# A change to a kernel

A Trainium2 kernel in raw Bass. Each change is traced through the code before it is run; then its result is given, and at the end why.

## The inputs

From the reference program:

~~~python
D_MODEL = 1024
BATCH = 1
SEQ = 128
DEPTH = 1
DEC_BATCH = 1
DEC_SEQ = 1024
PAST_LEN = 128
GRID_W = 64
D_MIX = D_MODEL
D_POOL = D_MIX // 2
POOL_WINDOWS = (2, 4, 8, 16)
POOL_GROUP = D_POOL // len(POOL_WINDOWS)
D_SSM = D_MIX - D_POOL
SSM_P = 16
SSM_G = D_SSM // SSM_P
SSM_N = 64
D_FF = 4 * D_MODEL
EPS = 1e-6
kernel_name = "hybrid_pool_s5_dit_prefix_step"
F32 = jnp.float32
_drawn_inputs = setup_inputs
def setup_inputs(seed: int = 0) -> dict:
    key = jax.random.key(seed)
    ks = iter(jax.random.split(key, 40))
    def nrm(shape, scale):
        return jax.random.normal(next(ks), shape, F32) * scale
    n_idx = jnp.arange(SSM_N, dtype=F32)
    return {
        "x_prompt": nrm((BATCH, SEQ, D_MODEL), 1.0),
        "x_sample": nrm((DEC_BATCH, DEC_SEQ, D_MODEL), 1.0),
        "state_ssm": nrm((DEC_BATCH, DEPTH, 2, SSM_G, SSM_N, 2), 0.3),
        "c": nrm((DEC_BATCH, D_MODEL), 1.0),
        "c_ctx": nrm((D_MODEL,), 1.0),
        "norm_mix": 1.0 + nrm((DEPTH, D_MODEL), 0.02),
        "norm_mlp": 1.0 + nrm((DEPTH, D_MODEL), 0.02),
        "w_ada": nrm((DEPTH, D_MODEL, 6 * D_MODEL), 0.5 * D_MODEL ** -0.5),
        "b_ada": nrm((DEPTH, 6 * D_MODEL), 0.02),
        "w_in": nrm((DEPTH, D_MODEL, D_MIX), D_MODEL ** -0.5),
        "w_out": nrm((DEPTH, D_MIX, D_MODEL), D_MIX ** -0.5),
        "pool_w": nrm((DEPTH, len(POOL_WINDOWS), POOL_GROUP, POOL_GROUP), POOL_GROUP ** -0.5),
        "pool_scale": 1.0 + nrm((DEPTH, D_POOL), 0.1),
        "ssm_a_re": -0.5 + nrm((DEPTH, 2, SSM_G, SSM_N), 0.01),
        "ssm_a_im": math.pi * n_idx + nrm((DEPTH, 2, SSM_G, SSM_N), 0.01),
        "ssm_log_dt": jax.random.uniform(next(ks), (DEPTH, 2, SSM_G), F32,
                                         math.log(1e-3), math.log(1e-1)),
        "ssm_b_re": nrm((DEPTH, 2, SSM_G, SSM_N, SSM_P), (0.5 / SSM_P) ** 0.5),
        "ssm_b_im": nrm((DEPTH, 2, SSM_G, SSM_N, SSM_P), (0.5 / SSM_P) ** 0.5),
        "ssm_c_re": nrm((DEPTH, 2, SSM_G, SSM_P, SSM_N), (0.5 / SSM_N) ** 0.5),
        "ssm_c_im": nrm((DEPTH, 2, SSM_G, SSM_P, SSM_N), (0.5 / SSM_N) ** 0.5),
        "ssm_d": nrm((DEPTH, SSM_G, SSM_P), 1.0),
        "ssm_w_glu": nrm((DEPTH, D_SSM, D_SSM), D_SSM ** -0.5),
        "w_mlp1": nrm((DEPTH, D_MODEL, D_FF), D_MODEL ** -0.5),
        "w_mlp2": nrm((DEPTH, D_FF, D_MODEL), D_FF ** -0.5),
        "norm_out": 1.0 + nrm((D_MODEL,), 0.02),
    }
def setup_inputs(seed=0):
    import zlib
    import numpy as np
    out = dict(_drawn_inputs(seed))
    spreads = {}
    factors = {'state_ssm': 4.738,
     'norm_mix': 3.119,
     'norm_mlp': 6.582,
     'pool_scale': 2.874,
     'ssm_a_re': 4.353,
     'ssm_c_re': 5.579,
     'ssm_c_im': 5.411,
     'norm_out': 2.856}
    for name, (base, spread) in spreads.items():
        noise = np.random.default_rng([zlib.crc32(name.encode()), seed]).standard_normal(out[name].shape)
        drawn = base * np.exp(spread * noise) if base else spread * noise
        out[name] = __import__('jax').numpy.asarray(drawn.astype(out[name].dtype))
    for name, factor in factors.items():
        out[name] = (out[name] * factor).astype(out[name].dtype)
    return out
~~~

## The kernel

This version passes the check below. Parts that the changes do not touch are left out, as marked.

~~~python
import concourse.bass as bass
from concourse import mybir
F32 = mybir.dt.float32
F32R = mybir.dt.float32r
ALU = mybir.AluOpType
ACT = mybir.ActivationFunctionType
P = 128
D = 1024
KB = D // P
LAT, CTX = 1024, 128
T = LAT + CTX
TT = T // P
TG = 384
NG = T // TG
L = 8
CL, CC = LAT // L, CTX // L
CH = CL + CC
NR, NK = 16, CH // 16
KL = CL // 16
G, N, SP = 32, 64, 16
# ... lines 21 to 32 left out
GB = G // 2
# ... lines 34 to 42 left out
KBYTE = 1024
RESERVED = 16 * KBYTE + 128
def build(nc, x_prompt, x_sample, state_ssm, c, c_ctx, norm_mix, norm_mlp, w_ada, b_ada, w_in, w_out, pool_w,
          pool_scale, ssm_a_re, ssm_a_im, ssm_log_dt, ssm_b_re, ssm_b_im, ssm_c_re, ssm_c_im, ssm_d,
          ssm_w_glu, w_mlp1, w_mlp2, norm_out, inv_count, y_prompt, y_sample, new_state):
    V, S, PE, GP = nc.vector, nc.scalar, nc.tensor, nc.gpsimd
    def at(name, shape, offset, dt=F32):
        return nc.alloc_sbuf_tensor_at(name, list(shape), dt, offset=offset)
    R_X, R_W, R_RAW, R_A, R_U, R_P, R_S, R_C = (RESERVED + k * 512 for k in (0, 144, 208, 240, 304, 340, 376, 395))
    XH = at("x_hi", [P, KB, T], R_X, F32R)
    XL = at("x_lo", [P, KB, T], R_X + 36 * KBYTE, F32R)
    WH = [at(f"w_hi{i}", [P, 1024], R_W + i * 8 * KBYTE, F32R) for i in range(4)]
    WL = [at(f"w_lo{i}", [P, 1024], R_W + i * 8 * KBYTE + 4 * KBYTE, F32R) for i in range(4)]
    RAW = [at(f"raw{i}", [P, 1024], R_RAW + i * 4 * KBYTE) for i in range(4)]
    XS = [at(f"x_tile{i}", [P, D], R_W + (16 + 4 * i) * KBYTE if i < 2 else R_A + 4 * (i - 1) * KBYTE) for i in range(TT)]
# ... lines 58 to 91 left out
    ADA = [at(f"ada_cols{i}", [P, 2, KB], R_C + 9728 + 64 * i) for i in range(4)]
    COL = at("vector_cols", [P, 36], R_C + 9984)
# ... lines 94 to 101 left out
    H = [at("states_a", [P, G, NR, NK], R_P), at("states_b", [P, G, NR, NK], R_X + 18 * KBYTE)]
    E = [at("block_sums_a", [P, G, NK], R_S + 7680), at("block_sums_b", [P, G, NK], R_X + 72448)]
    FIN = at("ctx_final", [P, Q], R_C + 9472)
    CA = [at("from_state_a", [P, 2, GB, P], R_X), at("from_state_b", [P, 2, GB, P], R_W)]
# ... lines 106 to 109 left out
    Y = [at(f"y_chunks{i}", [P, GB, CH], R_U + i * 9216) for i in range(2)]
# ... lines 111 to 119 left out
    POOL = at("pool_in", [P, 4, T], R_A + 14336)
    PB = [at(f"sums{i}", [P, PADDED], R_X + 8960 * i) for i in range(2)]
# ... lines 122 to 124 left out
    PWS = at("pool_w_sb", [P, 4, P], R_X + 36 * KBYTE + 15872)
    INV = at("inv_count_b", [P, T], R_S + 4608)
    ACC = at("acc", [P, TT, D], R_U)
    YR = at("y_rows", [P, 4, T], R_U)
# ... lines 129 to 148 left out
    XT = [at("x_again0", [P, D], R_S + 4608), at("x_again1", [P, D], R_S)]
    BANK = [nc.alloc_psum_tensor(f"bank{i}", [P, 512], F32) for i in range(8)]
    def scratch(name, shape):
        return nc.dram_tensor(name, shape, F32, kind="Internal").ap()
    UD, YD = scratch("u_rows", (512, T)), scratch("ssm_rows", (512, T))
    GD = scratch("gates", (2, 2, D))
    names = ["raw0", "raw1", "raw2", "raw3", "ada_used", "w_hi", "w_split", "mm_act", "mm_dve", "ev_act",
# ... lines 156 to 158 left out
             "st_in", "str_ready", "h0_ready", "in_mm", "in_ev", "in_part", "ud_w0", "ud_w1", "ud_w2", "ud_w3", "u_in0", "u_in1", "u_in2", "u_in3",
             "wbt", "wbt_first", "wbt_mm", "wb_ready", "st_mm", "st_part", "st_act", "st_dve", "cs_in", "c_mm", "c_ready", "dd_in", "dd_ready",
             "pad_zero", "rz_zero", "pad_act", "pad_read", "inv_in", "inv_read", "pooled", "pw_in", "map_mm", "map_ev",
             "ca_ready", "kk_mm", "kk_ready", "loc_in0", "loc_in1", "filled", "cx_h", "y_mm", "y_ev", "yd_w0", "yd_w1", "yd_g", "yr0", "yr1", "yr2",
             "row2", "cols2", "gates_w", "acts", "part_ev", "gated", "xt_in0", "xt_in1", "xc_in", "root_inv", "gb_in", "y_split_hi", "y_split", "so", "so_hi",
             "mix_hi", "mix_pool", "mix_ready", "acc", "f_ready", "fin_mm", "fin_ready", "fin_out", "no_in",
             "w2_gated", "gated_ctx", "y_final", "out_w", "tabs", "ada0", "sqr"]
    sem = {n: nc.alloc_semaphore(n) for n in names}
    s = type("Sems", (), sem)
    x_in = [s.xt0, s.xt1, s.xt2, s.xt3, s.xt4, s.xt5, s.xt6, s.xt7, s.xt8]
# ... lines 169 to 192 left out
        i = (2, 3, 0, 1)[w - W_OUT2] if w < W_OUT1 else (w - W1) % 4
        return WH[i], WL[i]
    ada_v = w_ada[0].rearrange("(k p) n -> p k n", p=P)
# ... lines 196 to 205 stand in the diff
        if g == NG - 1:
            return YH[:], YL[:]
        cols = slice((g + 1) * TG, (g + 2) * TG)
        return XH[:, 4:KB, cols], XL[:, 4:KB, cols]
# ... lines 210 to 216 left out
    pad_ctx = PAD0[:, FLAT_CTX:FLAT_CTX + CTX]
    def halves(st):
        return (1, 0) if st == 0 else (1 << (st - 1), 1 << (st - 1))
    block = nc.Block()
# ... lines 221 to 226 stand in the diff
            m = n - 4
            if m < 0:
                return
            if m < FIRST_IN:
                sp.wait_ge(s.ada_used, m + 1)
            elif m < FIRST_ADA2:
                sp.wait_ge(s.w_split, m - FIRST_IN + 1)
            elif m < FIRST_GLU:
                sp.wait_ge(s.ada_used, N_ADA0 + m - FIRST_ADA2 + 1)
            else:
                sp.wait_ge(s.w_split, W_GLU + m - FIRST_GLU + 1)
        def load(n, dst, src):
            free(n)
            sp.dma_start(dst, src).then_inc(raw_in[n % 4], 16)
        def load_ada(n, part, k):
            load(n, RAW[n % 4][:], ada_v[:, k, part * D:(part + 1) * D])
        def load_ada_unit(u):
# ... lines 244 to 247 left out
            else:
                load(n, RAW[n % 4][0:1, :], b_ada[:, part * D:(part + 1) * D])
# ... lines 250 to 252 left out
        def load_u(b, h):
            sp.wait_ge(uds[2 * b + h], 16)
            ud = UD[(2 * b + h) * P:(2 * b + h + 1) * P, :].rearrange("(g p) t -> p g t", p=SP)
            for j in range(L):
                sp.dma_start(U[b][j * SP:(j + 1) * SP, 8 * h:8 * h + 8, :], ud[:, :, j * CH:(j + 1) * CH]).then_inc(u_in[b][h], 16)
        for i, (v, n) in enumerate(((c[0], 8), (c_ctx, 8), (norm_mix[0], 8), (norm_mlp[0], 8), (pool_scale[0], 4))):
            sp.dma_start(VEC[8 * i:8 * i + n, :], v.rearrange("(k p) -> k p", p=P)).then_inc(s.vec_in, 16)
        sp.dma_start(ST[:].rearrange("q n r -> q (n r)"), state_ssm[0, 0].rearrange("d g n r -> (d g) (n r)")).then_inc(s.st_in, 16)
# ... lines 261 to 270 left out
            load_ada_unit(u)
        def load_rows(first, row0, i):
            n = first + i
# ... lines 274 to 280 stand in the diff
                  .then_inc(yd_w[b], 16)
        yds = YD.rearrange("(k p) (j c) -> p k j c", p=P, c=CH)
        def load_y(b, g):
            q = (s.yr0, s.yr1, s.yr2)[g]
            for k in range(2 * b, 2 * b + 2):
                dst = YR[:, k, :]
                if g < 2:
                    sp.dma_start(lat_j3(dst[:, g * TG:(g + 1) * TG]), yds[:, k, 3 * g:3 * g + 3, 0:CL]).then_inc(q, 16)
                else:
                    sp.dma_start(lat_j3(dst[:, 2 * TG:LAT]), yds[:, k, 6:8, 0:CL]).then_inc(q, 16)
                    sp.dma_start(dst[:, LAT:T].rearrange("p (j c) -> p j c", c=CC), yds[:, k, :, CL:CH]).then_inc(q, 16)
# ... lines 292 to 298 left out
        sp.wait_ge(yd_w[0], 16 * 2 * L)
        sp.wait_ge(s.y_mm, 8)
        for g in range(NG):
# ... lines 302 to 304 left out
        sp.wait_ge(yd_w[1], 16 * L)
        sp.wait_ge(s.yd_g, 16 * L)
        sp.wait_ge(s.y_mm, 16)
        for g in range(NG):
# ... lines 309 to 311 left out
        sp.wait_ge(s.fin_ready, 1)
        sp.dma_start(new_state[0, 0].rearrange("d g n r -> (d g) (n r)"), STO[:].rearrange("q n r -> q (n r)")).then_inc(s.fin_out, 16)
        for i in range(N_HALF):
            load_rows(FIRST_OUT1, 0, i)
        def load_mlp(i, f0, col):
            n = FIRST_MLP + i
            if i < 2:
                dst, src = RAW[n % 4][:].rearrange("p (k f) -> p k f", k=4), w1_v[:, 4 * i:4 * i + 4, col]
            else:
                dst, src = RAW[n % 4][:], w_mlp2[0, f0, :]
            sp.dma_start(dst, src).then_inc(raw_in[n % 4], 16)
        for i in range(4):
# ... lines 324 to 331 stand in the diff
                load_mlp(i, bass.ds(ch * FC + (i - 2) * P, P) if i >= 2 else None, bass.ds(ch * FC, FC))
        for n, t in enumerate(FINAL_ORDER):
            sp.wait_ge(s.y_final, n + 1)
# ... lines 335 to 343 stand in the diff
        GP.memset(ID[:], 0.0).then_inc(s.id_zero, 1)
        gp.wait_ge(s.id_zero, 1)
        GP.affine_select(out=ID[:], in_=ID[:], compare_op=ALU.not_equal, fill=1.0, base=0, pattern=[[-1, P]],
                         channel_multiplier=1).then_inc(s.id_ready, 1)
        gp.wait_ge(s.id_ready, 1)
        GP.memset(SGN[0:N, :], -1.0).then_inc(s.sgn_ready, 1)
        gp.wait_ge(s.sgn_ready, 1)
        GP.memset(SGN[N:P, :], 1.0).then_inc(s.sgn_ready, 1)
        gp.wait_ge(s.sgn_ready, 2)
        GP.memset(ONE[:], 1.0).then_inc(s.sgn_ready, 1)
        for t in range(TT):
            if t:
                gp.wait_ge(s.ada_used, t)
# ... lines 357 to 364 stand in the diff
            gp.wait_ge(s.dd_in, 16)
            GP.tensor_tensor(DD[:], DD[:], ID[0:SP, 0:SP].unsqueeze(1).to_broadcast([SP, G, SP]), ALU.mult).then_inc(s.dd_ready, 1)
        gp.wait_ge(s.st_mm, 16)
        for k, src in enumerate((ssm_c_re, ssm_c_im, ssm_c_re)):
            gp.dma_start(CS[:, :, k, :], src[0].rearrange("d (b g) p n -> (g p) (d b) n", g=8)).then_inc(s.cs_in, 16)
        gp.wait_ge(s.in_mm, 24)
        gp.dma_start(PWS[:], pool_w[0].rearrange("i c d -> c i d")).then_inc(s.pw_in, 16)
# ... lines 372 to 378 left out
        def load_counts(gi):
            if gi:
                gp.wait_ge(s.inv_read, gi)
                gp.wait_ge(s.inv_in, 16 * gi)
            gp.dma_start(INV[:], inv_count[gi].partition_broadcast(P)).then_inc(s.inv_in, 16)
# ... lines 384 to 392 left out
        gp.wait_ge(s.gates_w, 16 * 4)
        load_counts(0)
        yd = YD.rearrange("(g p) t -> p g t", p=SP)
# ... lines 396 to 402 stand in the diff
                  .then_inc(s.yd_g, 16)
        gp.wait_ge(s.cx_h, 2)
        gp.wait_ge(s.y_mm, 16)
        gp.wait_ge(s.y_split, 2 * NG)
# ... lines 407 to 410 left out
        def load_again(t):
            gp.dma_start(XT[t % 2][:], xs_v[:, t, :]).then_inc(xt_in[t % 2], 16)
        gp.wait_ge(s.inv_read, 4)
        load_again(0)
        gp.wait_ge(s.mix_ready, 12)
        load_again(1)
        for t in range(TT):
# ... lines 418 to 424 stand in the diff
                GP.tensor_tensor(ACC[:, t, half], ACC[:, t, half], XT[t % 2][:, half], ALU.add).then_inc(s.acc, 1)
            if t + 2 < L:
                gp.wait_ge(s.acc, 2 * t + 2)
# ... lines 428 to 431 left out
        with gp.Fori(0, NFC - 1) as ch:
            for i in range(18):
                gp.wait_ge(s.ev_dve, ch * 18 + (ADDED + i + 1))
                gp.wait_ge(s.acc, ch * 18 + (ADDED + i))
                a = ACC[:, i // 2, (i % 2) * 512:(i % 2) * 512 + 512]
                GP.tensor_tensor(a, a, BT[i % 4][:], ALU.add).then_inc(s.acc, 1)
    @block.scalar
    def _(act):
# ... lines 440 to 442 left out
        for k, src in enumerate((ssm_b_re, ssm_b_im, ssm_b_re)):
            act.dma_start(BRW[:, k].rearrange("q n p -> q (n p)"), src[0].rearrange("d g n p -> (d g) (n p)")).then_inc(s.b_in, 16)
        for k in range(2):
            part = PARTS[k]
            act.dma_start(BIAS0[:, k * D:(k + 1) * D], b_ada[:, part * D:(part + 1) * D]).then_inc(s.bias0_in, 16)
        act.wait_ge(s.col_ready, 1)
        S.activation(COL[:, 0:16], COL[:, 0:16], ACT.Silu).then_inc(s.silu_done, 1)
# ... lines 450 to 455 left out
        S.activation(SH[:], RT[:], ACT.Sin, scale=0.5).then_inc(s.tab_sin, 1)
        for i in range(4):
            act.wait_ge(s.b_mm, i + 1)
            h = i % 2
            S.activation((BX if i < 2 else BY)[:, :, 8 * h:8 * h + 8].rearrange("n q p -> n p q"),
                         BANK[4 + i][:].rearrange("n (p q) -> n p q", p=8), ACT.Copy).then_inc(s.b_out, 1)
        def stats(t, src, dump, base):
            S.activation(dump, src, ACT.Square, accum_out=STAT[0][:, t:t + 1]).then_inc(s.sq, 1)
            act.wait_ge(s.sq, base + t + 1)
            S.activation(STAT[1][:, t:t + 1], STAT[0][:, t:t + 1], ACT.Sqrt, bias=EPSB[:], scale=1.0 / D).then_inc(s.root, 1)
        def affine(t, ht, ada, base):
# ... lines 467 to 471 left out
            for k in range(4, KB):
                S.activation(ht[t % len(ht)][:, k, :], turn_banks(t)[1][:, (k - 4) * P:(k - 3) * P], ACT.Identity,
                             scale=ADA[ada][:, cond, k:k + 1], bias=ADA[ada + 1][:, cond, k:k + 1]).then_inc(s.aff_a, 1)
        def round_hi(t, ht, base):
            act.wait_ge(s.aff_a, 4 * (base + t + 1))
            act.wait_ge(s.aff_d, 4 * (base + t + 1))
            S.activation(XH[:, :, t * P:(t + 1) * P], ht[t % len(ht)][:], ACT.Copy).then_inc(s.h_hi, 1)
        def split_hi(w, n):
# ... lines 480 to 489 left out
            elif w < W1:
                act.wait_ge(s.mm_act, A_STRAIGHT)
                if w > W_OUT1:
                    act.wait_ge(s.mix_pool, 3)
                    act.wait_ge(s.map_mm, 12)
            else:
                act.wait_ge(s.mm_dve, 18)
# ... lines 497 to 503 stand in the diff
            for hf in range(2):
                act.wait_ge(s.ada_mm, part + 1)
                if n_row:
                    act.wait_ge(s.ada_cols, n_row)
                S.activation(ROW0[:], BANK[2 * part + hf][0:2, :], ACT.Copy).then_inc(s.row_ready, 1)
# ... lines 509 to 518 left out
        def turned_wb(k):
            b, d, i = k // 8, k // 4 % 2, k % 4
            act.wait_ge(s.wbt_mm, k + 1)
            S.activation(WB[b][:, d, 4 * i:4 * i + 4, :].rearrange("p q c -> p (q c)"), BANK[4 + k % 4][:], ACT.Copy)\
             .then_inc(s.wb_ready, 1)
        def project(a):
            i, g = IN_SEQ[a]
            act.wait_ge(s.in_mm, a + 1)
            src = BANK[a % 4][:, 0:TG]
            if a == 0:
                act.wait_ge(s.tabs, 4)
                act.wait_ge(s.pe_small, 3)
            if i < 4:
# ... lines 532 to 558 stand in the diff
            S.activation(E[b][:, q:q + 2, :], edge, ACT.Copy).then_inc(s.st_act, 1)
        def c_out(b):
            act.wait_ge(s.c_mm, b + 1)
            src = BANK[6 + b % 2]
            S.activation(C1[:, 8 * b:8 * b + 8, :].rearrange("p q c -> p (q c)"), src[:, 0:P], ACT.Copy, scale=CSG[:])\
             .then_inc(s.c_ready, 1)
            S.activation(C2[:, 8 * b:8 * b + 8, :].rearrange("p q c -> p (q c)"), src[:, P:2 * P], ACT.Copy, scale=-1.0)\
             .then_inc(s.c_ready, 1)
        for a in range(NG * N_IN):
# ... lines 568 to 571 left out
            if g == NG - 1 and i + 2 < N_IN:
# ... lines 573 to 582 left out
        def pad(gi):
            if gi == 0:
                act.wait_ge(s.pad_zero, 1)
                act.wait_ge(s.in_part, 8)
                act.wait_ge(s.in_ev, 24)
            else:
                act.wait_ge(s.pad_read, gi)
            S.activation(pad_rows, POOL[:, gi, 0:LAT].rearrange("p (r c) -> p r c", c=GW), ACT.Copy).then_inc(s.pad_act, 1)
            S.activation(pad_ctx, POOL[:, gi, LAT:T], ACT.Copy).then_inc(s.pad_act, 1)
        n_half = [0]
        def ada_row(part, hf):
# ... lines 594 to 603 left out
            for i in range(2):
                S.activation(row[:, 256 * i:256 * i + 256], BANK[4 + part % 2][64 * hf + 32 * i:64 * hf + 32 * i + 2, 0:256], ACT.Copy)\
# ... lines 606 to 609 left out
        def ada_col(part, hf):
            act.wait_ge(s.cols2, 2 * (part - 3) + hf + 1)
            cols = BANK[4 + part % 2][:, 256 + 8 * hf:264 + 8 * hf].rearrange("p (k a) -> p a k", a=2)
            S.activation(ADA[3 if part == 3 else 2][:, :, 4 * hf:4 * hf + 4], cols, ACT.Copy).then_inc(s.acts, 1)
        def kernels_out(b, i):
            act.wait_ge(s.kk_mm, 8 * b + i + 1)
            if b == 1 and i in (0, 4):
                act.wait_ge(s.in_mm, 24)
            S.activation(KK[b][i // 4][:, 2 * (i % 4):2 * (i % 4) + 2].rearrange("p g e c -> p (g e c)"), BANK[6 + i % 2][0:SP, 0:480], ACT.Copy)\
# ... lines 619 to 639 stand in the diff
            kernels_out(0, i)
        ada_row(3, 0)
        kernels_out(0, 6)
# ... lines 643 to 669 left out
        def y_hi(b):
# ... lines 671 to 673 left out
            for g, q in enumerate((s.yr0, s.yr1, s.yr2)):
                act.wait_ge(q, 16 * (4 if g == 2 else 2) * (b + 1))
                S.activation(y_split(g)[0][:, 2 * b:2 * b + 2], YR[:, 2 * b:2 * b + 2, g * TG:(g + 1) * TG], ACT.Copy)\
# ... lines 677 to 685 left out
        for g in range(NG):
            for m in range(4):
# ... lines 688 to 690 left out
                S.activation(SZ[a % 2][:], BANK[a % 4][:, 0:TG], ACT.Sigmoid).then_inc(s.ev_act, 1)
                a += 1
        act.wait_ge(s.so, 12)
        for o_ in range(18):
            act.wait_ge(s.mm_dve, o_ + 1)
            S.activation(ACC[:, o_ // 2, (o_ % 2) * 512:(o_ % 2) * 512 + 512], BANK[o_ % 4][:], ACT.Copy).then_inc(s.part_ev, 1)
# ... lines 697 to 711 left out
        for t in range(1, TT + LAG + 1):
# ... lines 713 to 722 left out
            if u < TT:
                act.wait_ge(s.root_inv, u + 1)
                S.activation(XN[u % 2][:], ACC[:, u, :], ACT.Copy, scale=STAT[2][:, u:u + 1]).then_inc(s.xn, 1)
# ... lines 726 to 728 left out
        def w_hi_loop(ch, i, ahead):
# ... lines 730 to 735 left out
            S.activation(w_split_bufs(w)[0][:], RAW[n % 4][:], ACT.Copy).then_inc(s.w_hi, 1)
        def relu_out(ch, i):
# ... lines 738 to 740 left out
            S.activation(RL[i % 2][:], BANK[i % 4][:, 0:TG], ACT.Relu).then_inc(s.ev_act, 1)
# ... lines 742 to 748 left out
        def act_final_chunk():
            ch = NFC - 1
            for i in range(6):
                if i in (2, 3):
                    act.wait_ge(s.w2_gated, i - 1)
                    act.wait_ge(s.mm_dve, ch * 18 + B_STRAIGHT)
                    S.activation(w_split_bufs(W1 + i)[0][:], W2G[i - 2][:], ACT.Copy).then_inc(s.w_hi, 1)
                relu_out(ch, i)
            for i in range(2):
                act.wait_ge(s.mm_act, ch * 6 + (A_STRAIGHT + 6))
                S.activation(w_split_bufs(W1 + i)[0][:], RAW[(FIRST_MLP + 2 + i) % 4][:], ACT.Copy).then_inc(s.w_hi, 1)
# ... lines 760 to 762 left out
        for n, t in enumerate(FINAL_ORDER):
# ... lines 764 to 766 left out
            S.activation(SQ[:], ACC[:, t, :], ACT.Square, accum_out=STAT[0][:, t:t + 1]).then_inc(s.sq, 1)
            act.wait_ge(s.sq, 2 * TT + n + 1)
            S.activation(STAT[1][:, t:t + 1], STAT[0][:, t:t + 1], ACT.Sqrt, bias=EPSB[:], scale=1.0 / D).then_inc(s.root, 1)
    @block.vector
    def _(dve):
# ... lines 772 to 776 left out
        tt, ts, stt = V.tensor_tensor, V.tensor_scalar, V.scalar_tensor_tensor
# ... lines 778 to 783 left out
        V.tensor_copy(COL[:], BANK[7][:, 0:36]).then_inc(s.col_ready, 1)
# ... lines 785 to 788 left out
        V.tensor_scalar(KT[:], KT[:], MAGIC, None, ALU.subtract).then_inc(s.tab_th, 1)
# ... lines 790 to 813 left out
        V.tensor_copy(TAB[:, :, N:P], TAB[:, :, 0:N]).then_inc(s.tabs, 1)
# ... lines 815 to 841 left out
        def normed(t, src, dst, base):
            dve.wait_ge(s.root, base + t + 1)
            then(V.reciprocal(STAT[2][:, t:t + 1], STAT[1][:, t:t + 1]))
            ts(dst, src, STAT[2][:, t:t + 1], None, ALU.mult).then_inc(s.xn, 1)
# ... lines 846 to 854 left out
        def round_lo(t, ht, base):
            dve.wait_ge(s.h_hi, base + t + 1)
            tt(XL[:, :, t * P:(t + 1) * P], ht[t % len(ht)][:], XH[:, :, t * P:(t + 1) * P].bitcast(F32), ALU.subtract).then_inc(s.h_lo, 1)
        def split_lo(w, n):
            dve.wait_ge(s.w_hi, w + 1)
            hi, lo = w_split_bufs(w)
            tt(lo[:], RAW[n % 4][:], hi[:].bitcast(F32), ALU.subtract).then_inc(s.w_split, 1)
# ... lines 862 to 916 left out
        for k in range(4):
            cols = BANK[7][:, 64 + 8 * k:72 + 8 * k].rearrange("p (k a) -> p a k", a=2)
            if k < 2:
                ada_scale(ADA[0], cols, 16, k)
            else:
                V.tensor_copy(ADA[1][:, :, 4 * (k - 2):4 * (k - 2) + 4], cols).then_inc(s.ada0, 1)
# ... lines 923 to 930 left out
        def fold(b, level, q0, nq, src, dst):
# ... lines 932 to 940 left out
            tt(q_[0:N], src[N:P], ai[N:P], ALU.mult).then_inc(s.dve, 1)
            tt(q_[N:P], src[0:N], ai[0:N], ALU.mult).then_inc(s.dve, 1)
# ... lines 943 to 945 left out
            tt(dst, dst, p_, ALU.add).then_inc(s.dve, 1)
# ... lines 947 to 1005 left out
        def pool_window(gi):
            w = 2 << gi
            dve.wait_ge(s.pad_act, 2 * (gi + 1))
# ... lines 1009 to 1013 left out
            for st in range(gi + 1):
# ... lines 1015 to 1025 left out
                if st == 0:
                    ins.then_inc(s.pad_read, 1)
                    dve.wait_ge(s.pad_read, gi + 1)
# ... lines 1029 to 1032 left out
            for st in range(gi + 1):
                back, ahead = halves(st)
                ext = w // 2 - (1 << st)
                dst = PB[st % 2]
# ... lines 1037 to 1040 left out
            dve.wait_ge(s.inv_in, 16 * (gi + 1))
            then(tt(CTXB[:], CTXB[:], INV[:, LAT:T], ALU.mult))
            tt(rows(src, 0, ROWS), rows(src, 0, ROWS), INV[:, 0:LAT].rearrange("p (r c) -> p r c", c=GW), ALU.mult).then_inc(s.inv_read, 1)
            dve.wait_ge(s.inv_read, gi + 1)
            then(tt(POOL[:, gi, LAT:T], CTXB[:], POOL[:, gi, LAT:T], ALU.subtract))
            tt(lat_in, rows(src, 0, ROWS), lat_in, ALU.subtract).then_inc(s.pooled, 1)
            dve.wait_ge(s.pooled, gi + 1)
# ... lines 1048 to 1079 left out
        for gi in range(2):
            pool_window(gi)
# ... lines 1082 to 1087 left out
        for cond in range(2):
            then(stt(ADA[2][:, cond, :], ADA[2][:, cond, :], 1.0, COL[:, 24:32], ALU.add, ALU.mult))
        for b in range(2):
            for g in range(NG):
                dve.wait_ge(s.y_split_hi, NG * b + g + 1)
                hi, lo = (v[:, 2 * b:2 * b + 2] for v in y_split(g))
                tt(lo, YR[:, 2 * b:2 * b + 2, g * TG:(g + 1) * TG], hi.bitcast(F32), ALU.subtract).then_inc(s.y_split, 1)
# ... lines 1095 to 1097 left out
        for g in range(NG):
            cols = slice(g * TG, (g + 1) * TG)
            for m in range(4):
# ... lines 1101 to 1103 left out
                tt(SO[:], SZ[a % 2][:], YR[:, m, cols], ALU.mult).then_inc(s.so, 1)
                dve.wait_ge(s.so, a + 1)
                then(V.tensor_copy(XH[:, 4 + m, cols], SO[:]))
                tt(XL[:, 4 + m, cols], SO[:], XH[:, 4 + m, cols].bitcast(F32), ALU.subtract).then_inc(s.mix_ready, 1)
                a += 1
        pool_window(2)
        split_lo(W_OUT1, FIRST_OUT1)
        pool_window(3)
        for gi in range(3):
# ... lines 1113 to 1122 stand in the diff
        for t in range(TT + LAG + 1):
            if t < TT:
                for n in range(2):
# ... lines 1126 to 1138 left out
        def lo_loop(ch, i, ahead):
# ... lines 1140 to 1142 left out
            tt(lo[:], RAW[n % 4][:], hi[:].bitcast(F32), ALU.subtract).then_inc(s.w_split, 1)
        def square(ch, i):
            g, m = i // 2, i % 2
            cols = slice(g * TG, (g + 1) * TG)
# ... lines 1147 to 1152 left out
            V.tensor_copy(FH[:, m, cols], FT[i % 2][:]).then_inc(s.sqr, 1)
            dve.wait_ge(s.sqr, ch * 12 + (2 * i + 2))
            tt(FL[:, m, cols], FT[i % 2][:], FH[:, m, cols].bitcast(F32), ALU.subtract).then_inc(s.f_ready, 1)
# ... lines 1156 to 1170 left out
        def final_chunk():
            ch = NFC - 1
            dve.wait_ge(s.acc, ADDED + ch * 18)
            for i in range(6):
# ... lines 1175 to 1179 left out
                if i in (3, 4):
                    hi, lo = w_split_bufs(W1 + i - 1)
                    dve.wait_ge(s.w_hi, ch * 4 + (W1 + i))
                    tt(lo[:], W2G[i - 3][:], hi[:].bitcast(F32), ALU.subtract).then_inc(s.w_split, 1)
            for i in range(18):
# ... lines 1185 to 1193 left out
                if i in (1, 2):
                    hi, lo = w_split_bufs(W1 + i - 1)
                    dve.wait_ge(s.w_hi, ch * 4 + (W1 + 4 + i))
                    tt(lo[:], RAW[(FIRST_MLP + 1 + i) % 4][:], hi[:].bitcast(F32), ALU.subtract).then_inc(s.w_split, 1)
                if i >= 3 and i % 2 == 1:
                    final(i // 2 - 1)
        def final(n):
# ... lines 1201 to 1203 left out
            stt(ACC[:, t, :], ACC[:, t, :], STAT[2][:, t:t + 1], NO[:], ALU.mult, ALU.mult).then_inc(s.y_final, 1)
# ... lines 1205 to 1210 left out
    def _(pe):
        mm = PE.matmul
# ... lines 1213 to 1266 left out
        def project(a, k0, k1):
            i, g = IN_SEQ[a]
            if k0 == 0:
# ... lines 1270 to 1273 left out
                if a >= 4:
                    pe.wait_ge(s.in_ev, a - 3)
# ... lines 1276 to 1307 left out
        def states(i):
# ... lines 1309 to 1313 left out
            if i == 16:
                pe.wait_ge(s.in_ev, 24)
            if 4 <= i < 16 or i >= 20:
                pe.wait_ge(s.st_act, i - 3)
            bank = BANK[4 + i % 4 if b == 0 else i % 4]
# ... lines 1319 to 1348 left out
        for a in range(2, NG * N_IN):
# ... lines 1350 to 1370 left out
        def kernel_pair(b, i):
# ... lines 1372 to 1378 left out
            for n in range(2):
                gl = 2 * i + n
                g = b * GB + gl
                o = BANK[6 + i % 2][0:SP, n * 240:(n + 1) * 240]
                mm(o[:, 0:112], B1[:, G + g, :], CA[b][:, 1, gl, SP:P], start=(n == 0), stop=False, skip_group_check=True)
                mm(o[:, 112:128], B1[:, G + g, :], C1[:, G + g, :], start=False, stop=False, skip_group_check=True)
                mm(o[:, 112:128], B1[:, g, :], C1[:, g, :], start=False, stop=False, skip_group_check=True)
                mm(o[:, 112:128], ID[0:SP, 0:SP], DD[:, g, :], start=False, stop=True, skip_group_check=True)
                last = mm(o[:, 128:240], B1[:, g, :], CA[b][:, 0, gl, 0:112], start=False, stop=True, skip_group_check=True)
            last.then_inc(s.kk_mm, 1)
        def y_pair(b, i):
            if i == 0:
# ... lines 1391 to 1429 stand in the diff
            kernel_pair(0, i)
            ada_unit2(13 + i)
            if i >= 6:
# ... lines 1433 to 1451 left out
        def out_block(o_, w0):
# ... lines 1453 to 1459 left out
            for r in range(N_HALF):
                k, (wh, wl) = (4 if o_ < 18 else 0) + r, w_split_bufs(w0 + r)
                last = three(BANK[o_ % 4][:], (XH[:, k, t * P:(t + 1) * P], XL[:, k, t * P:(t + 1) * P]),
# ... lines 1463 to 1465 left out
        a = 0
        for g in range(NG):
            pe.wait_ge(s.y_split, NG + g + 1)
# ... lines 1469 to 1475 stand in the diff
                    wh, wl = (v[:].rearrange("p (k f) -> p k f", k=2)[:, k % 2, m * P:(m + 1) * P] for v in w_split_bufs(W_GLU + k // 2))
                    last = three(BANK[a % 4][:, 0:TG], (wh, wl), (yh[:, k], yl[:, k]), k == 0, k == 3)
                last.then_inc(s.mm_act, 1)
                a += 1
        def hidden(ch, outs):
            for i in outs:
# ... lines 1482 to 1487 left out
                for k in range(KB):
                    wh, wl = (v[:].rearrange("p (k f) -> p k f", k=4)[:, k % 4, m * P:(m + 1) * P] for v in w_split_bufs(W1 + k // 4))
                    last = three(BANK[i % 4][:, 0:TG], (wh, wl), (XH[:, k, g * TG:(g + 1) * TG], XL[:, k, g * TG:(g + 1) * TG]),
# ... lines 1491 to 1524 left out
        for o_ in range(18):
            pe.wait_ge(s.mix_ready, 4 * (o_ // 6 + 1))
            out_block(o_, W_OUT2)
            if o_ in MAP_AT:
# ... lines 1529 to 1535 stand in the diff
                out_block(18 + 2 * t + n, W_OUT1)
            if t >= LAG - 1:
# ... lines 1538 to 1549 left out
        hidden(NFC - 1, range(6))
        back_final()
    block.__exit__(None, None, None)
# ... lines 1553 to 1559 stand in the diff
        t = np.arange(n)
        return np.clip(t + w // 2, 0, n) - np.clip(t - w // 2, 0, n)
    out = np.empty((4, T), np.float32)
    for i in range(4):
        w = 2 << i
        out[i, :LAT] = (1.0 / np.outer(span(ROWS, w), span(GW, w))).ravel()
        out[i, LAT:] = 1.0 / span(CTX, w)
    return out
def kernel(**inputs):
    import numpy as np
# ... lines 1570 to 1579 stand in the diff
~~~

## The check

Each version is built for the chip and then run in the instruction-level simulator with its race detector on. The run must end, and the outputs must be finite and agree with the reference within bounds. A version can fail by a data race, a semaphore race, a deadlock, NaN or inf, wrong values, a read of memory that it has not written, or a refusal by the build. The simulator fills memory that was never written with NaN and refuses most reads of bytes that still belong to an earlier tile.

## Change 1, to the kernel above

~~~diff
--- before.py
+++ after.py
@@ -196,10 +196,8 @@
     in_v = w_in[0].rearrange("(k p) n -> p k n", p=P)
     glu_v = ssm_w_glu[0].rearrange("(k p) n -> p k n", p=P)
     w1_v = w_mlp1[0].rearrange("(k p) n -> p k n", p=P)
-    xs_v = x_sample[0].rearrange("(c j) d -> c j d", j=L)
-    xp_v = x_prompt[0].rearrange("(c j) d -> j c d", j=L)
-    ys_v = y_sample[0].rearrange("(c j) d -> c j d", j=L)
-    yp_v = y_prompt[0].rearrange("(c j) d -> j c d", j=L)
+    xs_v = x_sample.rearrange("(j c) d -> c j d", j=L)
+    ys_v = y_sample.rearrange("(j c) d -> c j d", j=L)
     A_STRAIGHT = 12
     B_STRAIGHT, ADDED = 36, 18
     def y_split(g):
@@ -221,6 +219,20 @@
     block.__enter__()
     def lat_j3(ap):
         return ap.rearrange("p (j c) -> p j c", c=CL)
+    def lat_jrk(ap):
+        return ap.rearrange("p (j r k) -> p j r k", r=NR, k=KL)
+    def map_parts(i):
+        g = i % NG
+        lat = (slice(0, TG), slice(3 * g, 3 * g + 3)) if g < 2 else (slice(0, 256), slice(6, 8))
+        return lat, g == NG - 1
+    def map_evs(i):
+        return 4 * (i // NG) + (1, 2, 4)[i % NG]
+    def by_block(ap, ks):
+        return ap[:, 0:LAT].rearrange("p (j r k) -> p k r j", j=L, k=KL)[:, ks]
+    def ctx_by_chunk(ap):
+        return ap[:, LAT:T].rearrange("p (j c) -> p c j", c=CC)
+    def in_order(ap):
+        return ap.rearrange("p (k r j) -> p k r j", r=NR, j=L)
     @block.sync
     def _(sp):
         def free(n):
@@ -274,7 +286,7 @@
             load(n, RAW[n % 4][:], w_out[0, (row0 + i) * P:(row0 + i + 1) * P, :])
         yd = YD.rearrange("(g p) t -> p g t", p=SP)
         def store_y(b, h):
-            sp.wait_ge(s.y_ev, 8 * b + 4 * (h + 1))
+            sp.wait_ge(s.y_ev, 2 * (8 * b + 4 * (h + 1)))
             g0 = b * GB + 8 * h
             for j in range(0, L, 1 + b):
                 sp.dma_start(yd[:, g0:g0 + 8, j * CH:(j + 1) * CH], Y[b][j * SP:(j + 1) * SP, 8 * h:8 * h + 8, :])\
@@ -324,8 +336,7 @@
             sp.wait_ge(s.w_split, W1 + i - 4 + 1)
             load_mlp(i, slice((i - 2) * P, (i - 1) * P) if i >= 2 else None, slice(0, FC))
         sp.wait_ge(s.acc, 14)
-        for j in range(L):
-            sp.dma_start(XT[0][j * CC:(j + 1) * CC, :], xp_v[j]).then_inc(s.xc_in, 16)
+        sp.dma_start(XT[0][:], x_prompt[:]).then_inc(s.xc_in, 16)
         with sp.Fori(1, NFC) as ch:
             for i in range(4):
                 sp.wait_ge(s.w_split, ch * 4 + (W1 + i - 4 + 1))
@@ -335,9 +346,8 @@
             if t < L:
                 sp.dma_start(ys_v[:, t, :], ACC[:, t, :]).then_inc(s.out_w, 16)
             else:
-                for j in range(L):
-                    sp.dma_start(yp_v[j], ACC[j * CC:(j + 1) * CC, t, :]).then_inc(s.out_w, 16)
-        sp.wait_ge(s.out_w, 16 * (2 * L))
+                sp.dma_start(y_prompt[:], ACC[:, t, :]).then_inc(s.out_w, 16)
+        sp.wait_ge(s.out_w, 16 * TT)
         sp.wait_ge(s.fin_out, 16)
     @block.gpsimd
     def _(gp):
@@ -357,8 +367,7 @@
             if t < L:
                 gp.dma_start(XS[t][:], xs_v[:, t, :]).then_inc(x_in[t], 16)
             else:
-                for j in range(L):
-                    gp.dma_start(XS[t][j * CC:(j + 1) * CC, :], xp_v[j]).then_inc(x_in[t], 16)
+                gp.dma_start(XS[t][:], x_prompt[:]).then_inc(x_in[t], 16)
         def skip_weights():
             gp.wait_ge(s.cx_h, 1)
             gp.dma_start(DD[:].rearrange("p g c -> p (g c)"), ssm_d[0].rearrange("g p -> (g p)").partition_broadcast(SP)).then_inc(s.dd_in, 16)
@@ -396,7 +405,7 @@
         for h in range(2):
             if h:
                 load_counts(1)
-            gp.wait_ge(s.y_ev, 8 + 4 * (h + 1))
+            gp.wait_ge(s.y_ev, 2 * (8 + 4 * (h + 1)))
             g0 = GB + 8 * h
             for j in range(1, L, 2):
                 gp.dma_start(yd[:, g0:g0 + 8, j * CH:(j + 1) * CH], Y[1][j * SP:(j + 1) * SP, 8 * h:8 * h + 8, :])\
@@ -418,7 +427,7 @@
             if t < L:
                 gp.wait_ge(xt_in[t % 2], 16 * (t // 2 + 1))
             else:
-                gp.wait_ge(s.xc_in, 16 * L)
+                gp.wait_ge(s.xc_in, 16)
             for n in range(2):
                 gp.wait_ge(s.gated, 2 * t + n + 1)
                 half = slice(n * 512, n * 512 + 512)
@@ -497,7 +506,7 @@
             S.activation(w_split_bufs(w)[0][:], RAW[n % 4][:], ACT.Copy).then_inc(s.w_hi, 1)
         act.wait_ge(s.tabs, 2)
         for t in range(TT):
-            act.wait_ge(x_in[t], 16 if t < L else 16 * L)
+            act.wait_ge(x_in[t], 16)
             stats(t, XS[t][:], SQ0[:], 0)
         n_row = 0
         for part in range(2):
@@ -532,27 +541,28 @@
                 if i >= 2:
                     act.wait_ge(uds[i - 2], 16)
                 dst = PROJ[i % 2]
+                by_pos = dst[:].rearrange("p j (r k) -> p j r k", r=NR)
                 if g < 2:
-                    S.activation(dst[:, 3 * g:3 * g + 3, 0:CL], lat_j3(src), ACT.Copy).then_inc(s.in_ev, 1)
+                    S.activation(by_pos[:, 3 * g:3 * g + 3, :, 0:KL], lat_jrk(src), ACT.Copy).then_inc(s.in_ev, 1)
                 else:
-                    S.activation(dst[:, 6:8, 0:CL], lat_j3(src[:, 0:256]), ACT.Copy).then_inc(s.in_part, 1)
-                    S.activation(dst[:, :, CL:CH], src[:, 256:384].rearrange("p (j c) -> p j c", c=CC), ACT.Copy).then_inc(s.in_ev, 1)
+                    S.activation(by_pos[:, 6:8, :, 0:KL], lat_jrk(src[:, 0:256]), ACT.Copy).then_inc(s.in_part, 1)
+                    S.activation(by_pos[:, :, :, KL], src[:, 256:384].rearrange("p (j c) -> p j c", c=CC), ACT.Copy).then_inc(s.in_ev, 1)
                     act.wait_ge(s.in_ev, a + 1)
                     act.wait_ge(s.in_part, i + 1)
                     act.dma_start(UD[i * P:(i + 1) * P, :].rearrange("p (j c) -> p j c", c=CH), dst[:]).then_inc(uds[i], 16)
             else:
                 dst = POOL[:, i - 4, :]
-                dl = dst[:, 0:LAT].rearrange("p (c j) -> p j c", j=L)
+                dl = dst[:, 0:LAT].rearrange("p (k r j) -> p j r k", j=L, r=NR)
                 if g < 2:
-                    S.activation(dl[:, 3 * g:3 * g + 3, :], lat_j3(src), ACT.Copy).then_inc(s.in_ev, 1)
+                    S.activation(dl[:, 3 * g:3 * g + 3], lat_jrk(src), ACT.Copy).then_inc(s.in_ev, 1)
                 else:
-                    S.activation(dl[:, 6:8, :], lat_j3(src[:, 0:256]), ACT.Copy).then_inc(s.in_part, 1)
+                    S.activation(dl[:, 6:8], lat_jrk(src[:, 0:256]), ACT.Copy).then_inc(s.in_part, 1)
                     S.activation(dst[:, LAT:T].rearrange("p (c j) -> p j c", j=L),
                                  src[:, 256:384].rearrange("p (j c) -> p j c", c=CC), ACT.Copy).then_inc(s.in_ev, 1)
         def states_out(i):
             b, d, g0 = i // 16, i // 4 % 2, 8 * (i // 8 % 2) + 2 * (i % 4)
             act.wait_ge(s.st_mm, i + 1)
-            src = BANK[4 + i % 4 if b == 0 else i % 4][:, 0:2 * CH].rearrange("p (g k r) -> p g r k", g=2, r=NR)
+            src = BANK[4 + i % 4 if b == 0 else i % 4][:, 0:2 * CH].rearrange("p (g r k) -> p g r k", g=2, r=NR)
             q = d * GB + g0
             body, edge = (src[:, :, 0:NR - 1, :], src[:, :, NR - 1, :]) if d == 0 else (src[:, :, NR - 1:0:-1, :], src[:, :, 0, :])
             S.activation(H[b][:, q:q + 2, 1:NR, :], body, ACT.Copy).then_inc(s.st_part, 1)
@@ -619,21 +629,31 @@
              .then_inc(s.kk_ready, 1)
         def y_out(b, i):
             act.wait_ge(s.y_mm, 8 * b + i + 1)
-            S.activation(Y[b][:, 2 * i:2 * i + 2, :].rearrange("p g c -> p (g c)"), BANK[i % 4][:, 0:2 * CH], ACT.Gelu_apprx_tanh)\
+            src = BANK[i % 4][:, 0:2 * CH].rearrange("p (g r k) -> p g r k", g=2, r=NR)
+            S.activation(Y[b][:, 2 * i:2 * i + 2, 0:CL].rearrange("p g (r k) -> p g r k", r=NR), src[:, :, :, 0:KL], ACT.Gelu_apprx_tanh)\
              .then_inc(s.y_ev, 1)
+            S.activation(Y[b][:, 2 * i:2 * i + 2, CL:CH], src[:, :, :, KL], ACT.Gelu_apprx_tanh).then_inc(s.y_ev, 1)
         def map_bank(i):
             return BANK[i % 4] if i < 6 else BANK[(4, 5, 7)[i % 3]]
         def map_out(i):
             act.wait_ge(s.map_mm, NG * (i // NG + 1))
-            S.activation(POOL[:, i // NG, i % NG * TG:(i % NG + 1) * TG], map_bank(i)[:, 0:TG], ACT.Copy,
-                         scale=COL[:, 32 + i // NG:33 + i // NG]).then_inc(s.map_ev, 1)
+            gi, ((cols, ks), has_ctx) = i // NG, map_parts(i)
+            by = COL[:, 32 + gi:33 + gi]
+            S.activation(by_block(POOL[:, gi, :], ks), in_order(map_bank(i)[:, cols]), ACT.Copy, scale=by).then_inc(s.map_ev, 1)
+            if has_ctx:
+                S.activation(ctx_by_chunk(POOL[:, gi, :]), map_bank(i)[:, 256:384].rearrange("p (c j) -> p c j", j=L), ACT.Copy, scale=by)\
+                 .then_inc(s.map_ev, 1)
         def mix_hi(gi):
             act.wait_ge(s.pooled, 4)
-            act.wait_ge(s.map_ev, 9)
+            act.wait_ge(s.map_ev, map_evs(8))
             S.activation(XH[:, gi, :], POOL[:, gi, :], ACT.Copy).then_inc(s.mix_hi, 1)
         def map_hi(g):
             act.wait_ge(s.map_mm, 10 + g)
-            S.activation(XH[:, 3, g * TG:(g + 1) * TG], map_bank(9 + g)[:, 0:TG], ACT.Copy, scale=COL[:, 35:36]).then_inc(s.mix_hi, 1)
+            (cols, ks), has_ctx = map_parts(g)
+            S.activation(by_block(XH[:, 3, :], ks), in_order(map_bank(9 + g)[:, cols]), ACT.Copy, scale=COL[:, 35:36]).then_inc(s.mix_hi, 1)
+            if has_ctx:
+                S.activation(ctx_by_chunk(XH[:, 3, :]), map_bank(9 + g)[:, 256:384].rearrange("p (c j) -> p c j", j=L), ACT.Copy,
+                             scale=COL[:, 35:36]).then_inc(s.mix_hi, 1)
         for hf in range(2):
             ada_row(2, hf)
         for i in range(6):
@@ -1113,10 +1133,16 @@
             dve.wait_ge(s.mix_hi, gi + 1)
             tt(XL[:, gi, :], POOL[:, gi, :], XH[:, gi, :].bitcast(F32), ALU.subtract).then_inc(s.mix_pool, 1)
         for g in range(NG):
-            cols = slice(g * TG, (g + 1) * TG)
+            (cols, ks), has_ctx = map_parts(g)
+            bank = BANK[(4, 5, 7)[g]]
             dve.wait_ge(s.mix_hi, 4 + g)
-            stt(XL[:, 3, cols], BANK[(4, 5, 7)[g]][:, 0:TG], COL[:, 35:36], XH[:, 3, cols].bitcast(F32), ALU.mult, ALU.subtract)\
-               .then_inc(s.mix_pool, 1)
+            for n, k in enumerate(range(ks.start, ks.stop)):
+                stt(by_block(XL[:, 3, :], k), in_order(bank[:, cols])[:, n], COL[:, 35:36], by_block(XH[:, 3, :], k).bitcast(F32),
+                    ALU.mult, ALU.subtract).then_inc(s.mix_pool, 1)
+            if has_ctx:
+                dve.wait_ge(s.mix_hi, 7)
+                stt(ctx_by_chunk(XL[:, 3, :]), bank[:, 256:384].rearrange("p (c j) -> p c j", j=L), COL[:, 35:36],
+                    ctx_by_chunk(XH[:, 3, :]).bitcast(F32), ALU.mult, ALU.subtract).then_inc(s.mix_pool, 1)
         for w in range(1, N_HALF):
             split_lo(W_OUT1 + w, FIRST_OUT1 + w)
         dve.wait_ge(s.gb_in, 16)
@@ -1391,39 +1417,32 @@
                 pe.wait_ge(loc_in[b], 16 * 2 * L)
             pe.wait_ge(s.filled, 4 * b + 2 * (i // 4) + 2)
             if b or i >= 4:
-                pe.wait_ge(s.y_ev, 8 * b + i - 3)
+                pe.wait_ge(s.y_ev, 2 * (8 * b + i - 3))
             else:
                 pe.wait_ge(s.st_act, 32)
             for n in range(2):
                 g = 2 * i + n
                 o = BANK[i % 4][:, n * CH:(n + 1) * CH]
                 mm(o, LOC[b][:, g, :], U[b][:, g, :], start=True, stop=False, skip_group_check=True)
-                mm(o, CA[b][:, 0, g, :], H[b][:, g, :, :].rearrange("p r k -> p k r"), start=False, stop=False, skip_group_check=True)
-                last = mm(o, CA[b][:, 1, g, :], H[b][:, GB + g, NR - 1::-1, :].rearrange("p r k -> p k r"), start=False, stop=True,
+                mm(o, CA[b][:, 0, g, :], H[b][:, g, :, :], start=False, stop=False, skip_group_check=True)
+                last = mm(o, CA[b][:, 1, g, :], H[b][:, GB + g, NR - 1::-1, :], start=False, stop=True,
                           skip_group_check=True)
             last.then_inc(s.y_mm, 1)
         def channel_map(i):
             gi, g = i // NG, i % NG
             if i < 4:
-                pe.wait_ge(s.y_ev, 13 + i)
+                pe.wait_ge(s.y_ev, 2 * (13 + i))
             elif i < 6:
-                pe.wait_ge(s.map_ev, i - 3)
+                pe.wait_ge(s.map_ev, map_evs(i - 4))
             elif i < 9:
                 pe.wait_ge(s.acts, 4)
                 pe.wait_ge(s.row2, 16)
                 pe.wait_ge(s.kk_ready, 16)
             else:
-                pe.wait_ge(s.map_ev, i - 2)
+                pe.wait_ge(s.map_ev, map_evs(i - 3))
             pe.wait_ge(s.pooled, gi + 1)
-            out, src = BANK[i % 4] if i < 6 else BANK[(4, 5, 7)[i % 3]], POOL[:, gi, :]
-            lat = src[:, 0:LAT].rearrange("p (c j) -> p j c", j=L)
-            if g < 2:
-                last = mm(lat_j3(out[:, 0:TG]), PWS[:, gi, :], lat[:, 3 * g:3 * g + 3, :], start=True, stop=True)
-            else:
-                mm(lat_j3(out[:, 0:256]), PWS[:, gi, :], lat[:, 6:8, :], start=True, stop=True)
-                last = mm(out[:, 256:384].rearrange("p (j c) -> p j c", c=CC), PWS[:, gi, :],
-                          src[:, LAT:T].rearrange("p (c j) -> p j c", j=L), start=True, stop=True)
-            last.then_inc(s.map_mm, 1)
+            out = BANK[i % 4] if i < 6 else BANK[(4, 5, 7)[i % 3]]
+            mm(out[:, 0:TG], PWS[:, gi, :], POOL[:, gi, g * TG:(g + 1) * TG], start=True, stop=True).then_inc(s.map_mm, 1)
         for u in range(6, 13):
             ada_unit2(u)
         for i in range(8):
@@ -1469,7 +1488,7 @@
             yh, yl = y_split(g)
             for m in range(4):
                 if a < 4:
-                    pe.wait_ge(s.map_ev, (5, 6, 3, 4)[a])
+                    pe.wait_ge(s.map_ev, map_evs((4, 5, 2, 3)[a]))
                 else:
                     pe.wait_ge(s.ev_act, a - 3)
                 for k in range(4):
@@ -1529,7 +1548,7 @@
                 for i in range(NG):
                     channel_map(6 + NG * MAP_AT.index(o_) + i)
         pe.wait_ge(s.w_split, W_OUT1 + N_HALF)
-        pe.wait_ge(s.mix_pool, 6)
+        pe.wait_ge(s.mix_pool, 3 + KL + 1)
         pe.wait_ge(s.fin_ready, 1)
         for t in range(TT):
             for n in range(2):
@@ -1553,7 +1572,17 @@
 _INS = ["x_prompt", "x_sample", "state_ssm", "c", "c_ctx", "norm_mix", "norm_mlp", "w_ada", "b_ada", "w_in", "w_out",
         "pool_w", "pool_scale", "ssm_a_re", "ssm_a_im", "ssm_log_dt", "ssm_b_re", "ssm_b_im", "ssm_c_re", "ssm_c_im",
         "ssm_d", "ssm_w_glu", "w_mlp1", "w_mlp2", "norm_out"]
-_OUTS = [(1, CTX, D), (1, LAT, D), (1, 1, 2, G, N, 2)]
+_OUTS = [(CTX, D), (LAT, D), (1, 1, 2, G, N, 2)]
+def _rows_in(x):
+    n, d = x.shape[-2:]
+    if n == LAT:
+        return x.reshape(KL, NR, L, d).transpose(2, 1, 0, 3).reshape(n, d)
+    return x.reshape(CC, L, d).transpose(1, 0, 2).reshape(n, d)
+def _rows_out(x):
+    n, d = x.shape
+    if n == LAT:
+        return x.reshape(L, NR, KL, d).transpose(2, 1, 0, 3).reshape(1, n, d)
+    return x.reshape(L, CC, d).transpose(1, 0, 2).reshape(1, n, d)
 def _inverse_counts():
     import numpy as np
     def span(n, w):
@@ -1570,10 +1599,13 @@
     import concourse.bacc as bacc
     from concourse.bass_utils import run_bass_kernel_spmd
     nc = bacc.Bacc("TRN2", target_bir_lowering=False, num_devices=1)
-    arrays = {f"in_{n}": np.ascontiguousarray(inputs[n]) for n in _INS}
+    laid = {n: np.asarray(inputs[n]) for n in _INS}
+    laid.update({n: _rows_in(laid[n]) for n in ("x_prompt", "x_sample")})
+    arrays = {f"in_{n}": np.ascontiguousarray(laid[n]) for n in _INS}
     arrays["in_inv_count"] = _inverse_counts()
     args = [nc.dram_tensor(n, a.shape, mybir.dt.from_np(a.dtype), kind="ExternalInput").ap() for n, a in arrays.items()]
     outs = [nc.dram_tensor(f"out_{i}", shape, F32, kind="ExternalOutput").ap() for i, shape in enumerate(_OUTS)]
     build(nc, *args, *outs)
     r = run_bass_kernel_spmd(nc, [arrays], core_ids=[0])
-    return tuple(r.results[0][f"out_{i}"] for i in range(len(_OUTS)))
+    y_prompt, y_sample, new_state = (r.results[0][f"out_{i}"] for i in range(len(_OUTS)))
+    return _rows_out(y_prompt), _rows_out(y_sample), new_state
~~~

### Trace

1. The diff in its order.
 - `xs_v`/`ys_v` become `(j c)` views; `xp_v`/`yp_v` disappear.
 - Helpers `lat_jrk`, `map_parts`, `map_evs`, `by_block`, `ctx_by_chunk`, `in_order` are added.
 - `store_y` and the gpsimd Y store double their `y_ev` counts.
 - Context rows move in one DMA: `XT[0]`, `XS[8]`, `y_prompt`. `xc_in` goes to 16, `x_in[8]` to 16, `out_w` to 16*TT.
 - `project` writes PROJ in (r k) order and scatters POOL into natural (k r j) order; `states_out` reads (g r k).
 - `y_out` makes two activations. `map_out` and `map_hi` scatter, with an extra op for context.
 - DVE splits `XL[:, 3]` by k, with an extra context op.
 - PE: `y_pair` operands, `channel_map` contiguous, GLU waits, `mix_pool` 12.
 - Host: 2-D outputs, `_rows_in`, `_rows_out`.

2. Row order. L=8, CL=128, CC=16, CH=144, NR=16, KL=8, NK=9. `x.reshape(KL, NR, L, d).transpose(2, 1, 0, 3)` puts token (k r j) at row (j r k). `xs_v[:, t, :]` then takes rows t*128..t*128+127, so `XS[t]` holds j=t with c=(r k). `_rows_out` reshapes (L, NR, KL, d) and transposes by (2, 1, 0, 3), the inverse. Context goes to (j c), the order that the old loop over `xp_v[j]` built. Output shapes (128,1024) and (1024,1024) fit the DMAs. The layout closes.

3. DMA counts. `x_in[8]` now receives one increment of 16, and `act.wait_ge(x_in[t], 16)` takes it. `xc_in` is 16 against 16. `out_w` receives nine stores, 144 = 16*9. The load into `XT[0]` still follows `s.acc` 14, after t=6 has used that buffer. All balanced.

4. Projection to states. For g<2, `lat_jrk(src)` splits 384 as 3*16*8; `by_pos[:, 3*g:3*g+3, :, 0:KL]` has the same shape, [P,3,16,8]. For g=2 it is 256 = 2*16*8, and context [P,8,16] goes to `by_pos[:, :, :, KL]`. All 9 slots of every r are written before the UD DMA, which waits `in_ev` a+1 and `in_part` i+1. U is therefore (r k), the state bank is (g r k), and H is [NR, NK], so `H[b][:, g, :, :]` and the reversed view need no permutation. Both agree with U column by column, 144 wide.

5. Y output and its counts. `y_out` reads [P,2,16,8] into `Y[..., 0:CL]` and [P,2,16] into `CL:CH`, covering 144 columns. There are now two increments per pair, 32 in all. First reuse, b=0 i=4: wait 2, pair 0 complete. Middle, b=1 i=0: wait 2*5 = 10, pair 4 on bank 0 complete. `channel_map(3)`: 2*16 = 32. The stores wait 8, 16, 24, 32, and all of these are scaled. Any `y_ev` wait in left-out lines cannot be examined.

6. Pool order. `dl[:, 3*g:3*g+3]` scatters (j r k) into natural (k r j). `channel_map` reads 384 contiguous columns: g=0 gives k 0..2, g=1 gives k 3..5, g=2 gives k 6..7 and context. `in_order(bank[:, cols])` gives [P,3,16,8] or [P,2,16,8], matching `by_block(..., ks)`. Would `map_out(0)` overwrite columns that a later map still reads? It waits `map_mm` 3, when all three maps of the window have read. No overwrite.

7. `map_ev`. `map_evs` runs 1,2,4,5,6,8,9,10,12 for i=0..8. Map 4 waits 1 and map 5 waits 2. Map 9 waits `map_evs(6)` = 9 for bank 4; map 11 waits 12 for bank 7. GLU a=0..3 waits for maps 4,5,2,3, that is 6,8,4,5, and these are the last users of banks 0,1,2,3. `mix_hi` waits 12. Every bank's context read is included where PE writes it next.

8. `mix_pool`. Three rows, then 3+3+2 = 8 latent ops, then one context op: 12. `3 + KL + 1` is 12. Each `stt` has two free dims, [16,8], and takes one tensor from PSUM and one from SBUF, which is legal. The count closes.

9. `map_hi` against DVE. `mix_hi` reaches 3 by the rows, 4 and 5 by `map_hi(0)` and `map_hi(1)`, 6 by the latent op of `map_hi(2)`, 7 by its context op. For g=0 and g=1 DVE waits 4 and 5, when ACT has finished banks 4 and 5. For g=2, `dve.wait_ge(s.mix_hi, 4 + g)` is 6. At 6, ACT has finished reading `map_bank(11)[:, 0:256]`, bank 7, but its next instruction reads `map_bank(9 + g)[:, 256:384]`, the same bank 7. Does anything order that read against the DVE reads of bank 7 for k=6 and k=7? `dve.wait_ge(s.mix_hi, 7)` stands after the k loop, in `if has_ctx:`. ACT waits only `map_mm` 12 before both activations and nothing from DVE between them. So the ACT context read and the two DVE latent reads are unordered in one bank, on all four quadrants.

10. Do disjoint columns save it? The Trainium skill's PSUM page says that two engines in one bank and quadrant at once collide, reads against reads and disjoint columns included, and that the reads mostly return wrong data. Before the change ACT had a single activation per g, and DVE waited for its increment, so the bank was released before DVE entered. The second activation broke that exclusivity. DVE's six earlier short ops may delay it past the context read, but a delay is no order. The bytes written to XH are disjoint (k 6..7 against LAT:T), so the shared object is the bank.

11. Remaining places. The interleaved writes `by_block(XH[:, 3, :], ks)` and DVE's reads of earlier k touch different elements. The context `stt` follows `mix_hi` 7 and is ordered.

12. Weighing. Layout, shapes and counts close; no deadlock or wrong order appears. The riskiest access is the pair on bank 7 in step 9, which no printed line orders. Whether the detector reports two reads of one bank, or only an overlap that occurs in time, is the uncertainty. The forecast is a PSUM bank conflict between ACT and DVE, with a pass as the close alternative.

Verdict before the run: it fails with a data race (chance of passing: 47 in 100).

### Result

The version failed with a data race.

~~~text
PsumBankConflict: PSUM bank conflict (core 0): DVE READ(bank7) and the earlier Activation READ(bank7) both use PSUM bank 7, partitions 0-31, and nothing orders them: the earlier instruction is Activation instruction #360 and engine DVE is only synchronized with Activation instructions through #359.
Prior Instruction I-1479 : ACT Activation out=[dt.float32r@x_hi_49_set+4480:[[9216, 128], [1, 16], [16, 8]]] in=[dt.float32@bank7_set+256:[[512, 128], [1, 128]], 0, dt.float32@vector_cols_121_set+35:[[36, 128], [1, 1]], 0] func=ActivationFunctionType.Copy  update:S[mix_hi]++1
Current Instruction I-2875 : DVE TensorScalarPtr wait:S[mix_hi]>=6 out=[dt.float32r@x_lo_50_set+3462:[[9216, 128], [8, 16], [128, 8]]] in=[dt.float32@bank7_set:[[512, 128], [1, 128]], dt.float32@vector_cols_121_set+35:[[36, 128], [1, 1]], dt.float32@x_hi_49_set+3462:[[9216, 128], [8, 16], [128, 8]]] op0=AluOpType.mult reverse0=False op1=AluOpType.subtract reverse1=False apply_transpose=False is_tensor_scalar_addr=False is_scalar_tensor_tensor=True is_tensor_tensor_scan=False negate_second_output=False  update:S[mix_pool]++1
~~~

## Trying a fix

Step 9 found this. Activation instruction #360 is the context read of bank 7 in `map_hi(2)`, from column 256; DVE's `mix_hi` wait of 6 orders it only through #359. Before its first latent read, DVE must wait for 7, which moves the later wait forward.

~~~diff
--- before.py
+++ after.py
@@ -1136,10 +1136,9 @@
             (cols, ks), has_ctx = map_parts(g)
             bank = BANK[(4, 5, 7)[g]]
-            dve.wait_ge(s.mix_hi, 4 + g)
+            dve.wait_ge(s.mix_hi, 4 + g + has_ctx)
             for n, k in enumerate(range(ks.start, ks.stop)):
                 stt(by_block(XL[:, 3, :], k), in_order(bank[:, cols])[:, n], COL[:, 35:36], by_block(XH[:, 3, :], k).bitcast(F32),
                     ALU.mult, ALU.subtract).then_inc(s.mix_pool, 1)
             if has_ctx:
-                dve.wait_ge(s.mix_hi, 7)
                 stt(ctx_by_chunk(XL[:, 3, :]), bank[:, 256:384].rearrange("p (c j) -> p c j", j=L), COL[:, 35:36],
                     ctx_by_chunk(XH[:, 3, :]).bitcast(F32), ALU.mult, ALU.subtract).then_inc(s.mix_pool, 1)
~~~

The waits become 4, 5 and 7, so both Activation reads of bank 7 end before DVE enters it. The seventh increment depends on nothing that DVE does in this loop, so no cycle of waits appears, and `mix_pool` still reaches 12. The remaining risk is a second fault that this one hid, perhaps against a left-out wait on `y_ev` or a wrong value. The printed counts close, so a pass is likely. Chance of passing: 83 in 100.

The patched version passed the check.

The run confirms that moving the wait for 7 before the g=2 loop removes the reported conflict, and that no other fault shows under this check; the patched version was not run on a chip. The patch cures the fault and adds no more order than the bank requires. It gives up only the overlap of the context read with the two latent `stt` operations, which was the fault itself. No other printed place needs the same mend.

## Why change 1 failed

The deciding rule is the one step 10 takes from the Trainium skill's PSUM page: a bank and quadrant belongs to one engine at a time. Before the change, one increment of `mix_hi` released the whole bank.

By that page, if the two reads overlap in time on a chip, `PSUM_COLLISION` is raised and the run completes with status 1004. Whether they overlap on a chip was not tried.

The trace in hindsight. The forecast was right. Steps 9 and 10 decided it, and both hold. The result settles the doubt left in step 12: the checker does report two unordered reads of one bank. The pass of the patched version supports the other closures, among them `map_evs`, 12 for `mix_pool` and 144 for `out_w`. Step 5 left any `y_ev` waits in omitted lines open, and the patched version shows no failure there under this check.

To carry over. When one engine's single access to a PSUM bank is split into two instructions, check that another engine's accesses to the same bank and quadrant are ordered against both: one that follows must wait for the last of them, even where columns are disjoint and both engines only read.
